# A change to a kernel

A Trainium2 kernel in Tile. Each change is traced through the code before it is run; then its result is given, and at the end why.

## The inputs

From the reference program:

~~~python
D_MODEL = 1024
BATCH = 1
SEQ = 1024
DEPTH = 2
DEC_BATCH = 1
DEC_SEQ = 32
PAST_LEN = 256
CHUNK = 64
N_MIXERS = 2
N_SGU_LAYERS = (DEPTH + 1) // 2
N_POOL_LAYERS = DEPTH // 2
D_SGU = 2 * D_MODEL
SGU_GROUPS = 8
SGU_GROUP_DIM = D_SGU // SGU_GROUPS
SGU_LEN = 128
POOL_WINDOWS = (2, 4, 8, 16)
POOL_GROUPS = len(POOL_WINDOWS)
POOL_GROUP_DIM = D_MODEL // POOL_GROUPS
POOL_MAX_W = max(POOL_WINDOWS)
POOL_STATE = POOL_MAX_W - 1
D_FF = 4 * D_MODEL
N_MOD = 6
EPS = 1e-6
kernel_name = "hybrid_sgu_pool_stream_encoder_step"
_drawn_inputs = setup_inputs
def setup_inputs(seed: int = 0) -> dict:
    key = jax.random.key(seed)
    ks = jax.random.split(key, 20)
    f32 = jnp.float32
    nrm = lambda k, shape, s=1.0: (jax.random.normal(k, shape, f32) * s)
    return {
        "x_prompt": nrm(ks[0], (BATCH, SEQ, D_MODEL)),
        "x_sample": nrm(ks[1], (DEC_BATCH, DEC_SEQ, D_MODEL)),
        "cache_pool": nrm(ks[2], (N_POOL_LAYERS, DEC_BATCH, POOL_STATE, D_MODEL)),
        "c_prompt": nrm(ks[3], (BATCH, D_MODEL)),
        "c_sample": nrm(ks[4], (DEC_BATCH, D_MODEL)),
        "g_norm": 1.0 + nrm(ks[5], (DEPTH, 4, D_MODEL), 0.05),
        "w_ada": nrm(ks[6], (DEPTH, D_MODEL, N_MOD * D_MODEL), 0.5 * D_MODEL ** -0.5),
        "b_ada": nrm(ks[7], (DEPTH, N_MOD * D_MODEL), 0.02),
        "sgu_w_in": nrm(ks[8], (N_SGU_LAYERS, D_MODEL, 2 * D_SGU), D_MODEL ** -0.5),
        "sgu_g_v": 1.0 + nrm(ks[9], (N_SGU_LAYERS, D_SGU), 0.05),
        "sgu_w_s": nrm(ks[10], (N_SGU_LAYERS, SGU_GROUPS, SGU_LEN, SGU_LEN), SGU_LEN ** -0.5),
        "sgu_b_s": 1.0 + nrm(ks[11], (N_SGU_LAYERS, SGU_GROUPS, SGU_LEN), 0.1),
        "sgu_w_out": nrm(ks[12], (N_SGU_LAYERS, D_SGU, D_MODEL), D_SGU ** -0.5),
        "pool_w_grp": nrm(ks[13], (N_POOL_LAYERS, POOL_GROUPS, POOL_GROUP_DIM, POOL_GROUP_DIM), POOL_GROUP_DIM ** -0.5),
        "pool_scale": 1.0 + nrm(ks[14], (N_POOL_LAYERS, D_MODEL), 0.1),
        "ffn_w_up": nrm(ks[15], (DEPTH, D_MODEL, D_FF), D_MODEL ** -0.5),
        "ffn_w_down": nrm(ks[16], (DEPTH, D_FF, D_MODEL), D_FF ** -0.5),
    }
def setup_inputs(seed=0):
    import zlib
    import numpy as np
    out = dict(_drawn_inputs(seed))
    spreads = {}
    factors = {}
    for name, (base, spread) in spreads.items():
        noise = np.random.default_rng([zlib.crc32(name.encode()), seed]).standard_normal(out[name].shape)
        drawn = base * np.exp(spread * noise) if base else spread * noise
        out[name] = __import__('jax').numpy.asarray(drawn.astype(out[name].dtype))
    for name, factor in factors.items():
        out[name] = (out[name] * factor).astype(out[name].dtype)
    return out
~~~

## The kernel

This version passes the check below. Parts that the changes do not touch are left out, as marked.

~~~python
from collections import deque
from contextlib import ExitStack
import concourse.bass as bass
import concourse.tile as tile
from concourse import mybir
from concourse.masks import make_identity
from concourse._compat import with_exitstack
F32 = mybir.dt.float32
F32R = mybir.dt.float32r
AF = mybir.ActivationFunctionType
ALU = mybir.AluOpType
AX = mybir.AxisListType
P = 128
D = 1024
KB = D // P
SEQ = 1024
DEC = 32
SGU = 2048
FF = 4096
EPS = 1e-6
HALO = 16
NV = 2
TILES = [(0, 384, 0), (384, 384, 0), (768, 256, DEC)]
NT = len(TILES)
W_SLOTS = 16
RAW_SLOTS = 3
WINDOWS = (2, 4, 8, 16)
@with_exitstack
def tile_stream_encoder_step(
# ... lines 30 to 38 left out
    b_ada,
    sgu_w_in,
    sgu_g_v,
    sgu_w_s,
    sgu_b_s,
    sgu_w_out,
    pool_w_grp,
    pool_scale,
# ... lines 47 to 51 left out
    state_sgu_sample,
    state_pool_sample,
):
    nc = tc.nc
    act = nc.scalar.activation
    mm = nc.tensor.matmul
    time = {"pe": 0.0, "dve": 0.0}
    def tick(us):
        time["pe"] += us
        time["dve"] = max(time["dve"], time["pe"] - 3.0)
    def on_dve(op, fixed, rate):
        def run(out, *args, **kw):
            n = 1
            for k in out.shape[1:]:
                n *= k
            time["dve"] += fixed + n / rate
            return op(out, *args, **kw)
        return run
    tt = on_dve(nc.vector.tensor_tensor, 0.16, 930.0)
    stt = on_dve(nc.vector.scalar_tensor_tensor, 0.16, 840.0)
    ts = on_dve(nc.vector.tensor_scalar, 0.1, 930.0)
    def pool(name, **kw):
        return ctx.enter_context(tc.tile_pool(name=name, bufs=1, reuse_waits="tile", **kw))
    const = pool("const")
    work = pool("work")
    psum = pool("psum", space=bass.MemoryType.PSUM)
    dram = pool("dram", space=bass.MemoryType.DRAM)
    ncol = [p + s for _, p, s in TILES]
    segs = [
        [(0, p, 0)] + ([(p, s, 1)] if s else []) for _, p, s in TILES
    ]
    hh = [None] * NT
    hl = [None] * NT
    hs = const.tile([P, KB, 2 * DEC], F32R, name="hs")
    acc = [const.tile([P, KB, HALO + n], F32, name=f"acc{t}") for t, n in enumerate(ncol)]
    xd = [dram.tile([P, KB, n], F32, name=f"xd{t}") for t, n in enumerate(ncol)]
    vd = dram.tile([SEQ + DEC, SGU], F32, name="vd")
    LAST = [(0, 0, P), (P, 0, P), (ncol[-1] - P, P - DEC, DEC)]
    xtd = dram.tile([P, len(LAST), D], F32, name="xtd")
    ident = const.tile([P, P], F32, name="ident")
    make_identity(nc, ident)
    onesr = const.tile([P, P], F32R, name="ones")
    one = work.tile([P, 384], F32, tag="c", bufs=3, name="one")
    nc.vector.memset(one[:, :P], 1.0)
    nc.vector.tensor_copy(onesr, one[:, :P])
    ones = onesr.bitcast(F32)
    pick = const.tile([P, 64], F32, name="pick")
    nc.vector.memset(pick, 0.0)
    nc.vector.memset(pick[:, 31:32], 1.0)
    inv = const.tile([P, 16], F32, name="inv")
    epsT = const.tile([P, 1], F32, name="eps")
    nc.vector.memset(epsT, EPS * D / P)
    eps1 = const.tile([P, 1], F32, name="eps1")
    nc.vector.memset(eps1, EPS)
    for i in range(16):
        nc.vector.memset(inv[:, i : i + 1], 1.0 / (i + 1))
    def A(t, kb, c0=0, w=None):
        w = ncol[t] - c0 if w is None else w
        return acc[t][:, kb, HALO + c0 : HALO + c0 + w]
    def room(part, t, name, dtype=F32):
        return work.tile([P, KB, ncol[t]], dtype, tag=f"h{part}{t}", bufs=1, name=name)
    def ps_up(name):
        return psum.tile([P, 512], F32, tag="pu", bufs=2, name=name)
    def ps_dn(name):
        return psum.tile([P, 512], F32, tag="pd", bufs=3, name=name)
    def ps_ms(name):
        return psum.tile([P, 512], F32, tag="pm", bufs=3, name=name)
    def t_m(name):
        return work.tile([P, 384], F32, tag="m", bufs=3, name=name)
    def t_c(name):
        return work.tile([P, 384], F32, tag="c", bufs=3, name=name)
    def t_st(name):
        return work.tile([P, 4], F32, tag="st", bufs=6, name=name)
    def t_x(name, shape):
        return work.tile(shape, F32, tag="x3", bufs=3, name=name)
    def t_raw(name):
        return work.tile([P, 1024], F32, tag="raw", bufs=RAW_SLOTS, name=name)
# ... lines 129 to 139 left out
    for i, parts in enumerate(rows):
        n = sum(k for _, k in parts)
        raw = t_m(f"row{i}")
        at = 0
# ... lines 144 to 152 left out
        v = const.tile([P, n], F32, name=f"vec{i}")
        nc.vector.tensor_copy(v, pt[:, :n])
        vecs.append(v)
        if i == 2:
            csil = const.tile([P, KB, NV], F32, name="csil")
            nc.vector.tensor_copy(csil, pt[:, 64:80].rearrange("p (v k) -> p k v", v=NV))
            csil32 = work.tile([P, NV, 256], F32, tag="aa", bufs=1, name="csil32").rearrange(
# ... lines 160 to 167 left out
    def g_of(l, f):
        return gT[:, (l * 4 + f) * 8 : (l * 4 + f) * 8 + 8]
    ssx = const.tile([P, 9], F32, name="ssx")
    nc.vector.memset(ssx, 1.0)
    mod = const.tile([P, 2, 48, NV], F32, name="mod")
    coef = const.tile([P, 2, 4, NV, 8], F32, name="coef")
    stream = []
    witem = {}
    def add_w(key, ap, shape):
        stream.append(("w", key, ap, shape))
    def add_ada(l, j):
        sl, q = j // 2, j % 2
        stream.append(
            (
                "ada",
                (l, sl, q),
                w_ada[l][q * 512 : (q + 1) * 512, sl * 256 : (sl + 1) * 256].rearrange(
                    "(k p) f -> p k f", p=P
                ),
                (4, 256),
            )
        )
    def add_x(b):
        if b < 8:
            ap = x_prompt[0, b * P : (b + 1) * P, :]
        else:
            ap = x_sample[0]
        stream.append(("x", b, ap, None))
    def v_item(p, q):
        return (
            ("v", p, q),
            sgu_w_in[0][q * 256 : (q + 1) * 256, SGU + p * 512 : SGU + (p + 1) * 512].rearrange(
                "(k p) f -> p k f", p=P
            ),
            (2, 512),
        )
    def w_vpiece(p):
        for q in range(4):
            add_w(*v_item(p, q))
    def w_group(g):
        for k in range(2):
            f = 2 * g + k
            add_w(
                ("u", g, k),
                sgu_w_in[0][:, f * P : (f + 1) * P].rearrange("(k p) f -> p k f", p=P),
                (8, P),
            )
        for q in range(2):
            add_w(
                ("o", g, q),
                sgu_w_out[0][g * 256 : (g + 1) * 256, q * 512 : (q + 1) * 512].rearrange(
                    "(k p) d -> p k d", p=P
                ),
                (2, 512),
            )
    def w_chunk(n):
        l, c, _ = passes[n]
        for j in range(4):
            f = 4 * c + j
            add_w(
                ("up", n, j),
                ffn_w_up[l][:, f * P : (f + 1) * P].rearrange("(k p) f -> p k f", p=P),
                (8, P),
            )
        for q in range(4):
            add_w(
                ("dn", n, q),
                ffn_w_down[l][c * 512 : (c + 1) * 512, q * 256 : (q + 1) * 256].rearrange(
                    "(j p) d -> p j d", p=P
                ),
                (4, 256),
            )
    every = list(range(NT))
    passes = [(0, c, every) for c in range(6)]
    passes += [(0, c, [t]) for t in every for c in (6, 7)]
    passes += [(1, c, [t]) for t in every for c in (0, 1)]
    passes += [(1, c, every) for c in range(2, 8)]
    rest = []
    def some_ada(n):
        for _ in range(min(n, len(rest))):
            add_ada(*rest.pop(0))
    for b in range(3):
        add_x(b)
    for q in range(4):
        if q == 3:
            for b in range(3, 6):
# ... lines 254 to 256 left out
        for p in range(2):
            add_w(*v_item(p, q))
    first_ada = len(stream)
    for b in range(6, 9):
        add_x(b)
    rest += [(0, j) for j in range(16, 48)]
    some_ada(10)
    for p in range(2, 4):
        w_vpiece(p)
        some_ada(8)
    for g in range(8):
        w_group(g)
        if g > 0:
            some_ada(2)
    some_ada(99)
    rest += [(1, j) for j in (*range(8, 16), *range(8), *range(16, 48))]
    for n in range(len(passes)):
        w_chunk(n)
        if n > 0:
            some_ada(10)
    some_ada(99)
    worder = [s[1] for s in stream if s[0] == "w"]
    wpos = {k: i for i, k in enumerate(worder)}
    wdone = set()
    raws = {}
    loads = {}
    state = {"issued": 0, "next": 0, "raw": 0}
    deferred = []
    def in_raw(k):
        return not (stream[k][0] == "ada" and k < first_ada)
    def issue():
        while state["issued"] < len(stream):
            k = state["issued"]
            kind, key, ap, shape = stream[k]
            if in_raw(k):
                if state["raw"] == RAW_SLOTS:
# ... lines 293 to 295 left out
            else:
                r = work.tile([P, 1024], F32, tag="W", bufs=W_SLOTS, name=f"raw{k}")
            if kind == "x":
                nr = P if key < 8 else DEC
                i = nc.sync.dma_start(r[:nr, :], ap)
            else:
                i = nc.sync.dma_start(r.rearrange("p (a b) -> p a b", a=shape[0]), ap)
            raws[k] = r
            loads[key] = i.ins
            state["issued"] += 1
    def do_w(key, r):
        wh = work.tile([P, 1024], F32R, tag="W", bufs=W_SLOTS, name="wh_" + "_".join(map(str, key)))
        wl = work.tile([P, 1024], F32R, tag="W", bufs=W_SLOTS, name="wl_" + "_".join(map(str, key)))
        act(out=wh, in_=r, func=AF.Copy)
        tt(out=wl, in0=r, in1=wh.bitcast(F32), op=ALU.subtract)
        witem[key] = (wh, wl)
# ... lines 312 to 318 left out
        slot = {1: (0, 0), 2: (1, 1), 4: (2, 2), 5: (3, 3)}.get(which)
# ... lines 320 to 348 left out
        def fold():
            pb = ps_ms(f"adat{l}_{sl}")
            for h in range(2):
                nc.tensor.transpose(pb[:, h * P : (h + 1) * P], s[:, h * P : (h + 1) * P], ident)
            red = t_st(f"adar{l}_{sl}")
            nc.vector.tensor_reduce(
                out=red.rearrange("p (h m) -> p h m", h=2),
                in_=pb[:, :256].rearrange("p (h c m) -> p h m c", h=2, c=4)[:, :, 0:NV, :],
                op=ALU.add,
                axis=AX.X,
            )
            ada_finish(l, sl, red.rearrange("p (s h m) -> p s h m", s=1, h=2))
        deferred.append(fold)
    def do_ada(l, sl, q, r):
        if q == 0:
            ada_acc[0] = work.tile([P, NV, 256], F32, tag="aa", bufs=1, name=f"aa{l}_{sl}")
        aa = ada_acc[0]
# ... lines 366 to 395 left out
            def fold2():
                pb = ps_ms(f"adat{l}_{sl}")
                nc.tensor.transpose(pb[:, :P], s[:, :P], ident)
                ada_finish(
                    l,
                    sl - 3,
                    pb[:, :P].rearrange("p (v h m) -> p m h v", v=NV, h=2)[:, 0:4],
                )
            deferred.append(fold2)
        deferred.append(fold)
    def run_deferred():
        for _ in range(len(deferred)):
            deferred.pop(0)()
# ... lines 409 to 419 left out
        for half in range(2):
# ... lines 421 to 430 left out
    def stream_ready():
        k = state["next"]
        if k >= len(stream):
            return False
        if stream[k][0] == "w":
            i = wpos[stream[k][1]] - W_SLOTS // 2
            return i < 0 or worder[i] in wdone
        return True
    def stream_step():
        k = state["next"]
        kind, key, ap, shape = stream[k]
        issue()
        run_deferred()
        r = raws.pop(k)
        if kind == "w":
            do_w(key, r)
        elif kind == "ada":
            (do_ada_pe if k < first_ada else do_ada)(*key, r)
        else:
            do_x(key, r)
        state["next"] += 1
        if in_raw(k):
            state["raw"] -= 1
        issue()
    def need_w(key):
        while key not in witem:
            assert stream_ready(), key
            stream_step()
        return witem[key]
    def need_ada(l, which):
        k = max(i for i, s in enumerate(stream) if s[0] == "ada" and s[1] == (l, which * 4 + 3, 1))
        while state["next"] <= k:
            assert stream_ready()
            stream_step()
        run_deferred()
        run_deferred()
    def w_finish(key):
        wdone.add(key)
    fillers = deque()
    sticky = []
    turn = [0]
    gates = {}
    def pull(force=False):
        def open_(f):
            return force or gates.get(f[0], 0.0) <= time["pe"]
        if sticky:
            f = sticky[-1]
            if not open_(f):
                return False
            sticky.pop()
        else:
            ready = [f for f in list(fillers)[:2] if open_(f)]
            if not ready:
                return False
            turn[0] += 1
            f = ready[-1 if turn[0] % 3 == 2 else 0]
        try:
            step = next(f[1])
        except StopIteration:
            fillers.remove(f)
            return True
        if step is True:
            sticky.append(f)
        elif step is not False:
            gates[f[0]] = max(time["pe"], time["dve"]) + step
        return True
    def weave(streams=1):
        if streams:
            n = 0
            run_deferred()
            while n < streams and stream_ready():
                stream_step()
                n += 1
        while time["dve"] < time["pe"] and fillers:
            if not pull():
                break
    def finish(tag):
        while any(f[0] == tag for f in fillers):
            pull(True)
    def spread(t, ss, tag, out, dg):
        npr, nsm = TILES[t][1], TILES[t][2]
        blk = [(c * P, P) for c in range(npr // P)] + ([(npr, nsm)] if nsm else [])
        nb = len(blk)
        ms, r0, q = t_st(f"ms_{tag}"), t_st(f"r0_{tag}"), t_st(f"q_{tag}")
        ts(ms[:, :nb], ss[:, :nb], 1.0 / D, EPS, op0=ALU.mult, op1=ALU.add)
        act(out=r0[:, :nb], in_=ms[:, :nb], func=AF.Sqrt)
        nc.vector.reciprocal(out=r0[:, :nb], in_=r0[:, :nb])
        tt(out=q[:, :nb], in0=r0[:, :nb], in1=r0[:, :nb], op=ALU.mult)
        stt(out=q[:, :nb], in0=q[:, :nb], scalar=-0.5, in1=ms[:, :nb], op0=ALU.mult, op1=ALU.mult)
# ... lines 520 to 528 left out
    class Stat:
        def __init__(self, t, tag, split=True):
            self.t, self.tag, self.n, self.split = t, tag, ncol[t], split
        def square(self, k, src=None):
            if k == 0:
                self.sq = room("l", self.t, f"sq_{self.tag}")
            sq = self.sq
            w = 1 if src is None else 2
            act(
                out=sq[:, k, :] if w == 1 else sq[:, k : k + 2, :],
                in_=A(self.t, k) if w == 1 else src,
                func=AF.Square,
            )
            if w == 1:
                for j in [k - 1] if k < 7 else [6, 7]:
                    if j > 0:
                        tt(out=sq[:, 0, :], in0=sq[:, 0, :], in1=sq[:, j, :], op=ALU.add)
            else:
                for j in [k - 2] if k < 6 else [4, 6]:
                    if j > 0:
                        tt(out=sq[:, 0:2, :], in0=sq[:, 0:2, :], in1=sq[:, j : j + 2, :], op=ALU.add)
                if k == 6:
                    tt(out=sq[:, 0, :], in0=sq[:, 0, :], in1=sq[:, 1, :], op=ALU.add)
            if k + w == KB and self.split:
                self.parts = [
                    work.tile([P, 384], F32R, tag=g, bufs=3, name=f"s{g}_{self.tag}") for g in "cm"
                ]
                a, b = (x[:, : self.n] for x in self.parts)
                act(out=a, in_=sq[:, 0, :], func=AF.Identity, bias=epsT)
                stt(
                    out=b,
                    in0=sq[:, 0, :],
                    scalar=epsT,
                    in1=a.bitcast(F32),
                    op0=ALU.add,
                    op1=ALU.subtract,
                )
        def finish(self, out):
            n = self.n
            yield 1.2
            pn = ps_ms(f"pn_{self.tag}")
            for i, x in enumerate(self.parts):
                mm(pn[:, :n], onesr, x[:, :n], start=i == 0, stop=i == 1)
            tick(0.4)
            q = t_m(f"q_{self.tag}")[:, :n]
            r = work.tile([P, 384], F32, tag="rr", bufs=2, name=f"r_{self.tag}")[:, :n]
            act(out=r, in_=pn[:, :n], func=AF.Abs_reciprocal_sqrt, scale=1.0 / D)
            act(out=q, in_=r, func=AF.Square)
            yield 2.5
            stt(out=q, in0=pn[:, :n], scalar=-0.5 / D, in1=q, op0=ALU.mult, op1=ALU.mult)
            stt(out=r, in0=q, scalar=1.5, in1=r, op0=ALU.add, op1=ALU.mult)
            out.append(r)
            yield False
# ... lines 582 to 585 left out
        def load(k2):
            xos[k2] = t_x(f"xo_{tag}_{k2}", [P, 2, n])
            nc.sync.dma_start(xos[k2], xd[t][:, 2 * k2 : 2 * k2 + 2, :])
# ... lines 589 to 592 left out
        for half in range(2):
# ... lines 594 to 616 left out
    def modulate(st, l, cf, sh, keep=False):
        t = st.t
        got = []
        yield from st.finish(got)
        yield from apply(t, l, cf, sh, got[0])
    def apply(t, l, cf, sh, r, keep=False):
        hh[t] = room("h", t, f"hh{l}_{cf}_{t}", F32R)
        hl[t] = room("l", t, f"hl{l}_{cf}_{t}", F32R)
        for k in range(KB):
            for c0, w, v in segs[t]:
# ... lines 627 to 638 left out
                stt(
                    out=hl[t][:, k, c0 : c0 + w],
                    in0=a,
                    scalar=b,
                    in1=hh[t][:, k, c0 : c0 + w].bitcast(F32),
                    op0=ALU.add,
                    op1=ALU.subtract,
                )
            yield False
    def first_norm(t):
        n = ncol[t]
        nb = 3
        cp = t_c(f"r_h0_{t}")
        got = []
        yield from spread(t, ssx[:, 3 * t : 3 * t + nb], f"h0_{t}", got, cp)
        act(out=cp[:, :n], in_=got[0][:, :n], func=AF.Copy)
        yield "statistics"
        yield from apply(t, 0, 0, 0, cp, keep=True)
    def products(ps, n, terms):
        last = len(terms) - 1
        tick(3 * len(terms) * (0.004 + n / 2265.0))
        for i, (wh, wl, rh, rl) in enumerate(terms):
            mm(ps[:, :n], wh, rh, start=i == 0, stop=False)
            mm(ps[:, :n], wh, rl, start=False, stop=False)
            mm(ps[:, :n], wl, rh, start=False, stop=i == last)
    ssqv = const.tile([P, 9, 4], F32, name="ssqv")
    nc.vector.memset(ssqv, 1.0)
    def v_mm(ps, p, b, ks):
        if b < 8:
            t, c0, m = min(b // 3, 2), (b - 3 * min(b // 3, 2)) * P, P
        else:
            t, c0, m = 2, 256, DEC
        for k in ks:
            wh, wl = need_w(("v", p, k // 2))
            o = (k % 2) * 512
            if b == 8:
                a = hs[:, k, :]
                tick(0.46)
                mm(ps[: 2 * m, :], a, wh[:, o : o + 512], start=k == 0, stop=False)
                mm(ps[: 2 * m, :], a, wl[:, o : o + 512], start=False, stop=k == KB - 1)
                if k % 2 == 1:
                    w_finish(("v", p, k // 2))
                continue
            tick(0.69)
            a_h = hh[t][:, k, c0 : c0 + m]
            a_l = hl[t][:, k, c0 : c0 + m]
            mm(ps[:m, :], a_h, wh[:, o : o + 512], start=k == 0, stop=False)
            mm(ps[:m, :], a_h, wl[:, o : o + 512], start=False, stop=False)
            mm(ps[:m, :], a_l, wh[:, o : o + 512], start=False, stop=k == KB - 1)
    def v_end(ps, p, b):
        m = P if b < 8 else DEC
        vt = t_x(f"vt{p}_{b}", [P, 512])
        z = ps
        if b == 8:
            act(out=vt[:m, :], in_=ps[m : 2 * m, :], func=AF.Copy)
            tt(out=vt[:m, :], in0=vt[:m, :], in1=ps[:m, :], op=ALU.add)
            z = vt
        act(out=vt[:m, :], in_=z[:m, :], func=AF.Gelu_apprx_tanh)
        act(out=ps[:m, :], in_=vt[:m, :], func=AF.Square, accum_out=ssqv[:m, b, p : p + 1])
        nc.sync.dma_start(vd[b * P : b * P + m, p * 512 : (p + 1) * 512], vt[:m, :])
    def statistics(h):
        while next(h) != "statistics":
            pass
    def stream_to(kind, key):
        k = max(i for i, s in enumerate(stream) if s[0] == kind and s[1] == key)
        while state["next"] <= k:
            stream_step()
        run_deferred()
    early = [(0, 0), (0, 1), (0, 2), (1, 0), (1, 1)]
    early_ps = [(ps_dn if i < 3 else ps_up)(f"pv{p}_{b}") for i, (p, b) in enumerate(early)]
    h0, h1, h2 = (first_norm(t) for t in range(NT))
    stream_to("x", 2)
    statistics(h0)
    stream_to("ada", (0, 0, 1))
    for q in range(4):
        stream_to("w", ("v", 0, q))
        next(h0)
        stream_to("w", ("v", 1, q))
        next(h0)
        if q < 2:
            stream_to("ada", (0, q + 1, 1))
# ... lines 720 to 726 left out
        for ps, (p, b) in zip(early_ps, early):
            v_mm(ps, p, b, (2 * q, 2 * q + 1))
    for h in (h0, h1):
        for _ in h:
            pass
    for ps, (p, b) in zip(early_ps, early):
        v_end(ps, p, b)
    for _ in h2:
        pass
    nc.vector.tensor_copy(hs[:, :, 0:DEC], hh[NT - 1][:, :, 256 : 256 + DEC])
    nc.vector.tensor_copy(hs[:, :, DEC:], hl[NT - 1][:, :, 256 : 256 + DEC])
    rv = const.tile([P, 9], F32, name="rv")
    rms = const.tile([P, 9, 2], F32, name="rms")
    def v_rms(t):
        c = slice(3 * t, 3 * t + 3)
        x, m, q = rv[:, c], rms[:, c, 0], rms[:, c, 1]
        nc.vector.tensor_reduce(out=x, in_=ssqv[:, c, :], op=ALU.add, axis=AX.X)
        ts(m, x, 1.0 / SGU, EPS, op0=ALU.mult, op1=ALU.add)
        act(out=x, in_=m, func=AF.Sqrt)
        nc.vector.reciprocal(out=x, in_=x)
        tt(out=q, in0=x, in1=x, op=ALU.mult)
        stt(out=q, in0=q, scalar=-0.5, in1=m, op0=ALU.mult, op1=ALU.mult)
        stt(out=x, in0=q, scalar=1.5, in1=x, op0=ALU.add, op1=ALU.mult)
# ... lines 750 to 752 left out
    for p, b in v_order:
        ps = ps_dn(f"pv{p}_{b}")
        v_mm(ps, p, b, range(KB))
        v_end(ps, p, b)
        if p == 2 and b < NT:
            with tc.issue_after(loads[("v", 2, 3)]):
                nc.sync.dma_start(xd[b], acc[b][:, :, HALO:])
        if p == 3 and b % 3 == 2:
            v_rms(b // 3)
        weave()
    def sgu_state():
        for q in range(4):
            vs = t_x(f"vst{q}", [P, 512])
            nc.sync.dma_start(vs[:DEC, :], vd[SEQ : SEQ + DEC, q * 512 : (q + 1) * 512])
            gb = t_x(f"gvb{q}", [P, 512])
            nc.sync.dma_start(
                gb[:DEC, :], sgu_g_v[0, q * 512 : (q + 1) * 512].partition_broadcast(DEC)
            )
            stt(
                out=vs[:DEC, :],
                in0=vs[:DEC, :],
                scalar=rv[:DEC, 8:9],
                in1=gb[:DEC, :],
                op0=ALU.mult,
                op1=ALU.mult,
            )
            nc.sync.dma_start(state_sgu_sample[0, 0, :, q * 512 : (q + 1) * 512], vs[:DEC, :])
            yield False
    fillers.append(("state", sgu_state()))
    pending = []
    def flush():
        while pending:
            pending.pop(0)()
    def t_hid(kind, name):
        return work.tile([P, 384], F32R, tag="h" + kind, bufs=5 if kind == "h" else 4, name=name)
    def split(dst_hi, dst_lo, src, n):
        act(out=dst_hi[:, :n], in_=src[:, :n], func=AF.Copy)
        tt(out=dst_lo[:, :n], in0=src[:, :n], in1=dst_hi[:, :n].bitcast(F32), op=ALU.subtract)
    def accumulate(t, d, ps, first):
        n = ncol[t]
        if first:
            act(out=A(t, d), in_=ps[:, :n], func=AF.Copy)
        else:
            tt(out=A(t, d), in0=A(t, d), in1=ps[:, :n], op=ALU.add)
    def up_terms(wkey, t):
        wh, wl = need_w(wkey)
        return [
            (wh[:, k * P : (k + 1) * P], wl[:, k * P : (k + 1) * P], hh[t][:, k, :], hl[t][:, k, :])
            for k in range(KB)
        ]
    sgu_stack = ExitStack()
    sgu = sgu_stack.enter_context(tc.tile_pool(name="sgu", bufs=1, reuse_waits="tile"))
    def sgu_group(g):
        raw = sgu.tile([P, P], F32, tag="ws", bufs=1, name=f"ws{g}")
        nc.sync.dma_start(raw, sgu_w_s[0, g])
        bb = sgu.tile([P, P], F32, tag="bs", bufs=2, name=f"bs{g}")
        nc.sync.dma_start(bb, sgu_b_s[0, g].partition_broadcast(P))
        pt = ps_ms(f"wsT{g}")
        nc.tensor.transpose(pt[:, :P], raw, ident)
        wt = sgu.tile([P, P], F32, tag="wt", bufs=2, name=f"wt{g}")
        nc.vector.tensor_copy(wt, pt[:, :P])
        nc.vector.memset(wt[64:P, 0:64], 0.0)
        return wt, bb
    def sgu_item(g, t, wt, bb, after):
        n = ncol[t]
        col0, npr, nsm = TILES[t]
        nch = npr // P
        vl = t_x(f"vl{g}_{t}", [P, 3, 256])
        nc.sync.dma_start(
            vl[:, :nch, :],
            vd[col0 : col0 + npr, g * 256 : (g + 1) * 256].rearrange("(c p) d -> p c d", p=P),
        )
        if nsm:
            nc.sync.dma_start(vl[:nsm, nch, :], vd[SEQ : SEQ + nsm, g * 256 : (g + 1) * 256])
        wr = t_m(f"wr{g}_{t}")
        for c in range(nch):
            b = col0 // P + c
            ts(wr[:, c * P : (c + 1) * P], wt, rv[:, b : b + 1], None, op0=ALU.mult)
        if nsm:
            ts(wr[:nsm, npr : npr + nsm], wt[:nsm, :nsm], rv[:nsm, 8:9], None, op0=ALU.mult)
        hid = []
        def up(k):
            f = 2 * g + k
            ps = ps_up(f"pu{g}_{t}_{k}")
            products(ps, n, up_terms(("u", g, k), t))
            if t == NT - 1:
                w_finish(("u", g, k))
            u = t_m(f"u{g}_{t}_{k}")
            act(out=u[:, :n], in_=ps[:, :n], func=AF.Gelu_apprx_tanh)
            sp = ps_up(f"psp{g}_{t}_{k}")
            tick(0.24 * nch + 0.2)
            for c in range(nch):
                mm(
                    sp[:, c * P : (c + 1) * P],
                    vl[:, c, k * P : (k + 1) * P],
                    wr[:, c * P : (c + 1) * P],
                    start=True,
                    stop=True,
                )
            if nsm:
                mm(
                    sp[:, npr : npr + nsm],
                    vl[:nsm, nch, k * P : (k + 1) * P],
                    wr[:nsm, npr : npr + nsm],
                    start=True,
                    stop=True,
                )
            s = t_m(f"s{g}_{t}_{k}")
            stt(
                out=s[:, :npr].rearrange("p (c j) -> p c j", j=P),
                in0=sp[:, :npr].rearrange("p (c j) -> p c j", j=P),
                scalar=gvT[:, f : f + 1],
                in1=bb.unsqueeze(1).broadcast_to([P, nch, P]),
                op0=ALU.mult,
                op1=ALU.add,
            )
            if nsm:
                stt(
                    out=s[:, npr : npr + nsm],
                    in0=sp[:, npr : npr + nsm],
                    scalar=gvT[:, f : f + 1],
                    in1=bb[:, :nsm],
                    op0=ALU.mult,
                    op1=ALU.add,
                )
            tt(out=s[:, :n], in0=s[:, :n], in1=u[:, :n], op=ALU.mult)
            a, b = t_hid("h", f"ush{g}_{t}_{k}"), t_hid("l", f"usl{g}_{t}_{k}")
            split(a, b, s, n)
            hid.append((a, b))
        def down():
            for d in range(KB):
                ps = ps_dn(f"po{g}_{t}_{d}")
                wh, wl = need_w(("o", g, d // 4))
                terms = []
                for k in range(2):
                    o = k * 512 + (d % 4) * P
                    a, b = hid[k]
                    terms.append((wh[:, o : o + P], wl[:, o : o + P], a[:, :n], b[:, :n]))
                products(ps, n, terms)
                accumulate(t, d, ps, g == 0)
                if d == 0 and after is not None:
                    st = Stat(t, f"rs_{t}")
                if after is not None:
                    st.square(d)
                if t == NT - 1 and d % 4 == 3:
                    w_finish(("o", g, d // 4))
                weave(d % 2)
            if after is not None:
                after(st)
        up(0)
        weave()
        flush()
        up(1)
        weave()
        pending.append(down)
    def ffn_item(p, t, after):
        l, c, tiles = passes[p]
        last = t == tiles[-1]
        n = ncol[t]
        hid = []
        def up(j):
            ps = ps_up(f"pf{l}_{c}_{t}_{j}")
            products(ps, n, up_terms(("up", p, j), t))
            if last:
                w_finish(("up", p, j))
            r = t_m(f"r{l}_{c}_{t}_{j}")
            act(out=r[:, :n], in_=ps[:, :n], func=AF.Relu)
            a, b = t_hid("h", f"fh{l}_{c}_{t}_{j}"), t_hid("l", f"fl{l}_{c}_{t}_{j}")
            act(out=r[:, :n], in_=r[:, :n], func=AF.Square)
            split(a, b, r, n)
            hid.append((a, b))
        def down():
            for d in range(KB):
                ps = ps_dn(f"pg{l}_{c}_{t}_{d}")
                wh, wl = need_w(("dn", p, d // 2))
                terms = []
                for j in range(4):
                    o = j * 256 + (d % 2) * P
                    a, b = hid[j]
                    terms.append((wh[:, o : o + P], wl[:, o : o + P], a[:, :n], b[:, :n]))
                products(ps, n, terms)
                accumulate(t, d, ps, c == 0)
                if d == 0 and after is not None:
                    st = Stat(t, f"rf{l}_{t}", l == 0 or t < NT - 1)
                if after is not None:
                    st.square(d)
                    if l == 1 and t == NT - 1:
                        scale_last(d)
                        if d > 0:
                            turn_last(d - 1)
                if last and d % 2 == 1:
                    w_finish(("dn", p, d // 2))
                weave(d % 2)
            if after is not None:
                after(st)
        for j in range(4):
            up(j)
            weave()
            if j == 0:
                flush()
        pending.append(down)
    last_ps = {}
    def scale_last(d):
        t = NT - 1
        if d == 0:
            last_ps["x"] = room("h", 0, "xlast").rearrange("p k n -> p (k n)").rearrange(
                "p (b d) -> p b d", d=D
            )
            for i, (_, r0, nr) in enumerate(LAST):
                nc.sync.dma_start(last_ps["x"][r0 : r0 + nr, i, :], xtd[r0 : r0 + nr, i, :])
        for c0, w, v in segs[t]:
            a = A(t, d, c0, w)
            act(out=a, in_=a, func=AF.Copy, scale=coef[:, 1, 3, v, d : d + 1])
    def turn_last(d):
        half = d // 4
        for i, (c0, _, _) in enumerate(LAST):
            if d % 4 == 0:
                take = ps_up if half == 0 and i < 2 else (ps_ms if half == 0 or i < 2 else ps_dn)
                last_ps[(i, half)] = take(f"yT{i}_{half}")
            nc.tensor.transpose(
                last_ps[(i, half)][:, (d % 4) * P : (d % 4 + 1) * P], A(NT - 1, d, c0, P), ident
            )
    def mix_to_ffn(st, l):
        t = st.t
        out = []
        need_ada(l, 2)
        yield from residual(st, l, 1, f"r1_{l}_{t}", out)
        if l == 1 and t == NT - 1:
            yield 0.5
            for i, (c0, r0, nr) in enumerate(LAST):
                for half in range(2):
                    pt = ps_ms(f"xt{i}_{half}")
                    tick(0.5)
                    for k in range(4):
                        nc.tensor.transpose(
                            pt[:, k * P : (k + 1) * P], A(t, 4 * half + k, c0, P), ident
                        )
                    xt = t_x(f"xt{i}_{half}", [P, 512])
                    act(out=xt[r0 : r0 + nr, :], in_=pt[r0 : r0 + nr, :], func=AF.Copy)
                    d = slice(half * 512, half * 512 + 512)
                    nc.sync.dma_start(xtd[r0 : r0 + nr, i, d], xt[r0 : r0 + nr, :])
                    yield False
        need_ada(l, 4)
        yield from modulate(out[0], l, 2, 3)
    def to_ffn0(st):
        fillers.append((f"ffn0_{st.t}", mix_to_ffn(st, 0)))
    groups = {}
    u_order = [(g, t) for g in range(6) for t in range(NT)]
    u_order += [(g, t) for t in range(NT) for g in (6, 7)]
    for g, t in u_order:
        if t == 0:
            groups[g] = sgu_group(g)
        sgu_item(g, t, *groups[g], to_ffn0 if g == 7 else None)
    sgu_stack.close()
    late = pool("late")
    pool_ext = {}
    def to_pool(st):
        t = st.t
        n = ncol[t]
        npr, nsm = TILES[t][1], TILES[t][2]
        def run():
            need_ada(0, 5)
# ... lines 1015 to 1019 left out
            r = got[0]
            if nsm:
                ext = t_m("ext")
                pool_ext["e"] = ext.rearrange("p (k c) -> p k c", k=KB)
                for half in range(2):
                    cr = t_x(f"cache{half}", [P, 512])
                    nc.sync.dma_start(cr[:15, :], cache_pool[0, 0, :, half * 512 : (half + 1) * 512])
                    pt = ps_ms(f"cacheT{half}")
                    for i in range(4):
# ... lines 1029 to 1031 left out
                        )
                    nc.vector.tensor_copy(
                        pool_ext["e"][:, half * 4 : half * 4 + 4, 1:16],
                        pt[:, :64].rearrange("p (a b) -> p a b", a=4)[:, :, 0:15],
                    )
                nc.vector.memset(pool_ext["e"][:, :, 0:1], 0.0)
                yield False
            for k in range(KB):
# ... lines 1040 to 1128 left out
            for g in range(4):
                yield 0.5
                tick(8 * (0.01 + n / 1220.0))
                if g % 2 == 0:
                    wg = work.tile([P, 2, 256], F32, tag="aa", bufs=1, name=f"wg{t}_{g}")
                else:
                    wg = late.tile([P, 2, 256], F32, tag="wg", bufs=1, name=f"wg{t}_{g}")
                nc.sync.dma_start(wg, pool_w_grp[0, g].rearrange("(k p) d -> p k d", p=P))
                pss = []
                for e in range(2):
                    ps = ps_dn(f"pp{t}_{g}_{e}")
                    for k in range(2):
                        mm(ps[:, :n], wg[:, k, e * P : (e + 1) * P], A(t, 2 * g + k), start=k == 0, stop=k == 1)
                    pss.append(ps)
                for e in range(2):
                    d = 2 * g + e
                    act(out=A(t, d), in_=pss[e][:, :n], func=AF.Copy, scale=pscale[:, d : d + 1])
                    sp.square(d)
            yield from mix_to_ffn(sp, 1)
        fillers.append((f"ffn1_{t}", run()))
    def run_ffn(l, after):
        for p, (pl, c, tiles) in enumerate(passes):
            if pl != l:
                continue
            for t in tiles:
                if c == 0:
                    finish(f"ffn{l}_{t}")
                ffn_item(p, t, after if c == 7 else None)
    run_ffn(0, to_pool)
    def to_out(st):
        t = st.t
        col0, npr, nsm = TILES[t]
        blocks = [
            (c * P, P, y_prompt[0, col0 + c * P : col0 + (c + 1) * P, :]) for c in range(npr // P)
        ]
        if nsm:
            blocks.append((npr, nsm, y_sample[0]))
        def last():
            turn_last(KB - 1)
            pn = ps_dn("pn_last")
            nb = len(LAST)
            for i, (c0, _, _) in enumerate(LAST):
                mm(
                    pn[:, 2 * i : 2 * i + 2],
# ... lines 1173 to 1179 left out
            act(out=r, in_=sums, func=AF.Abs_reciprocal_sqrt, bias=eps1, scale=1.0 / D)
            ts(ms, sums, 1.0 / D, EPS, op0=ALU.mult, op1=ALU.add)
            tt(out=q, in0=r, in1=r, op=ALU.mult)
            stt(out=q, in0=q, scalar=-0.5, in1=ms, op0=ALU.mult, op1=ALU.mult)
            stt(out=r, in0=q, scalar=1.5, in1=r, op0=ALU.add, op1=ALU.mult)
            xt = last_ps["x"]
            dsts = [dst for _, _, dst in blocks]
            for i, (_, r0, nr) in enumerate(LAST):
                rows = slice(r0, r0 + nr)
                for half in range(2):
                    d = slice(half * 512, half * 512 + 512)
# ... lines 1191 to 1200 left out
        def run():
            need_ada(1, 5)
            if t == NT - 1:
                yield from last()
                return
            yield from residual(st, 1, 3, f"r2_1_{t}", [], store=False, stat=False)
            yield 0.5
            for c0, w, dst in blocks:
                tick(1.0)
                yo = t_raw(f"yo{t}_{c0}")
                for half in range(2):
                    pt = ps_ms(f"yT{t}_{c0}_{half}")
                    for i in range(4):
                        nc.tensor.transpose(pt[:w, i * P : (i + 1) * P], A(t, half * 4 + i, c0, w), ident)
                    act(out=yo[:w, half * 512 : (half + 1) * 512], in_=pt[:w, :], func=AF.Copy)
                nc.sync.dma_start(dst, yo[:w, :])
                yield False
# ... lines 1218 to 1222 left out
_INS = [
# ... lines 1224 to 1227 left out
_OUTS = [
# ... lines 1229 to 1234 left out
def kernel(**inputs):
# ... lines 1236 to 1244 left out
    for name in _INS:
        a = _np.ascontiguousarray(inputs[name])
        arrays[f"in_{name}_dram"] = a
        args.append(
            nc.dram_tensor(
# ... lines 1250 to 1252 left out
    for i, (shape, dtype) in enumerate(_OUTS):
        dt = _mybir.dt.from_np(_np.dtype(dtype))
        args.append(nc.dram_tensor(f"out_{i}_dram", shape, dt, kind="ExternalOutput").ap())
# ... lines 1256 to 1260 left out
~~~

## The check

Each version is built for the chip and then run in the instruction-level simulator with its race detector on. The run must end, and the outputs must be finite and agree with the reference within bounds. A version can fail by a data race, a semaphore race, a deadlock, NaN or inf, wrong values, a read of memory that it has not written, or a refusal by the build. The simulator fills memory that was never written with NaN and refuses most reads of bytes that still belong to an earlier tile. Tile gives a tile its slot at its first write; tiles of one tag take their slots in the order in which the code first writes them, while other ready work may be reordered; a deadlock over slots is found when the kernel is built.

## Change 1, to the kernel above

~~~diff
--- before.py
+++ after.py
@@ -58,7 +58,7 @@
     time = {"pe": 0.0, "dve": 0.0}
     def tick(us):
         time["pe"] += us
-        time["dve"] = max(time["dve"], time["pe"] - 3.0)
+        time["dve"] = max(time["dve"], time["pe"] - 4.0)
     def on_dve(op, fixed, rate):
         def run(out, *args, **kw):
             n = 1
@@ -82,7 +82,6 @@
     ]
     hh = [None] * NT
     hl = [None] * NT
-    hs = const.tile([P, KB, 2 * DEC], F32R, name="hs")
     acc = [const.tile([P, KB, HALO + n], F32, name=f"acc{t}") for t, n in enumerate(ncol)]
     xd = [dram.tile([P, KB, n], F32, name=f"xd{t}") for t, n in enumerate(ncol)]
     vd = dram.tile([SEQ + DEC, SGU], F32, name="vd")
@@ -204,22 +203,24 @@
     def w_vpiece(p):
         for q in range(4):
             add_w(*v_item(p, q))
-    def w_group(g):
-        for k in range(2):
-            f = 2 * g + k
-            add_w(
-                ("u", g, k),
-                sgu_w_in[0][:, f * P : (f + 1) * P].rearrange("(k p) f -> p k f", p=P),
-                (8, P),
-            )
+    def w_groups(gs):
+        for g in gs:
+            for k in range(2):
+                f = 2 * g + k
+                add_w(
+                    ("u", g, k),
+                    sgu_w_in[0][:, f * P : (f + 1) * P].rearrange("(k p) f -> p k f", p=P),
+                    (8, P),
+                )
         for q in range(2):
-            add_w(
-                ("o", g, q),
-                sgu_w_out[0][g * 256 : (g + 1) * 256, q * 512 : (q + 1) * 512].rearrange(
-                    "(k p) d -> p k d", p=P
-                ),
-                (2, 512),
-            )
+            for g in gs:
+                add_w(
+                    ("o", g, q),
+                    sgu_w_out[0][g * 256 : (g + 1) * 256, q * 512 : (q + 1) * 512].rearrange(
+                        "(k p) d -> p k d", p=P
+                    ),
+                    (2, 512),
+                )
     def w_chunk(n):
         l, c, _ = passes[n]
         for j in range(4):
@@ -238,10 +239,11 @@
                 (4, 256),
             )
     every = list(range(NT))
-    passes = [(0, c, every) for c in range(6)]
-    passes += [(0, c, [t]) for t in every for c in (6, 7)]
-    passes += [(1, c, [t]) for t in every for c in (0, 1)]
-    passes += [(1, c, every) for c in range(2, 8)]
+    passes = [(0, c, [t]) for t in every for c in (0, 1)]
+    passes += [(0, c, every) for c in range(2, 5)]
+    passes += [(0, c, [t]) for t in every for c in (5, 6, 7)]
+    passes += [(1, c, [t]) for t in every for c in (0, 1, 2)]
+    passes += [(1, c, every) for c in range(3, 8)]
     rest = []
     def some_ada(n):
         for _ in range(min(n, len(rest))):
@@ -264,16 +266,17 @@
     for p in range(2, 4):
         w_vpiece(p)
         some_ada(8)
-    for g in range(8):
-        w_group(g)
-        if g > 0:
-            some_ada(2)
-    some_ada(99)
     rest += [(1, j) for j in (*range(8, 16), *range(8), *range(16, 48))]
+    groups = [(g, g + 1) for g in range(0, 8, 2)]
+    for i, gs in enumerate(groups):
+        w_groups(gs)
+        if i < 3:
+            some_ada((6, 8, 8)[i])
+    wide = [n for n, (l, _, tiles) in enumerate(passes) if len(tiles) > 1]
     for n in range(len(passes)):
         w_chunk(n)
-        if n > 0:
-            some_ada(10)
+        if n in wide:
+            some_ada(8 if passes[n][0] == 0 else 2)
     some_ada(99)
     worder = [s[1] for s in stream if s[0] == "w"]
     wpos = {k: i for i, k in enumerate(worder)}
@@ -468,7 +471,6 @@
         wdone.add(key)
     fillers = deque()
     sticky = []
-    turn = [0]
     gates = {}
     def pull(force=False):
         def open_(f):
@@ -479,11 +481,9 @@
                 return False
             sticky.pop()
         else:
-            ready = [f for f in list(fillers)[:2] if open_(f)]
-            if not ready:
+            f = next((f for f in list(fillers)[:2] if open_(f)), None)
+            if f is None:
                 return False
-            turn[0] += 1
-            f = ready[-1 if turn[0] % 3 == 2 else 0]
         try:
             step = next(f[1])
         except StopIteration:
@@ -672,7 +672,7 @@
             wh, wl = need_w(("v", p, k // 2))
             o = (k % 2) * 512
             if b == 8:
-                a = hs[:, k, :]
+                a = hs[k // 4][:, k % 4, :]
                 tick(0.46)
                 mm(ps[: 2 * m, :], a, wh[:, o : o + 512], start=k == 0, stop=False)
                 mm(ps[: 2 * m, :], a, wl[:, o : o + 512], start=False, stop=k == KB - 1)
@@ -733,8 +733,15 @@
         v_end(ps, p, b)
     for _ in h2:
         pass
-    nc.vector.tensor_copy(hs[:, :, 0:DEC], hh[NT - 1][:, :, 256 : 256 + DEC])
-    nc.vector.tensor_copy(hs[:, :, DEC:], hl[NT - 1][:, :, 256 : 256 + DEC])
+    hs = []
+    for half in range(2):
+        x = work.tile([P, 384], F32R, tag="rr", bufs=2, name=f"hs{half}")[:, : 8 * DEC].rearrange(
+            "p (k n) -> p k n", k=4
+        )
+        ks = slice(4 * half, 4 * half + 4)
+        nc.vector.tensor_copy(x[:, :, 0:DEC], hh[NT - 1][:, ks, 256 : 256 + DEC])
+        nc.vector.tensor_copy(x[:, :, DEC:], hl[NT - 1][:, ks, 256 : 256 + DEC])
+        hs.append(x)
     rv = const.tile([P, 9], F32, name="rv")
     rms = const.tile([P, 9, 2], F32, name="rms")
     def v_rms(t):
@@ -784,7 +791,7 @@
         while pending:
             pending.pop(0)()
     def t_hid(kind, name):
-        return work.tile([P, 384], F32R, tag="h" + kind, bufs=5 if kind == "h" else 4, name=name)
+        return work.tile([P, 384], F32R, tag="h" + kind, bufs=5, name=name)
     def split(dst_hi, dst_lo, src, n):
         act(out=dst_hi[:, :n], in_=src[:, :n], func=AF.Copy)
         tt(out=dst_lo[:, :n], in0=src[:, :n], in1=dst_hi[:, :n].bitcast(F32), op=ALU.subtract)
@@ -805,34 +812,42 @@
     def sgu_group(g):
         raw = sgu.tile([P, P], F32, tag="ws", bufs=1, name=f"ws{g}")
         nc.sync.dma_start(raw, sgu_w_s[0, g])
-        bb = sgu.tile([P, P], F32, tag="bs", bufs=2, name=f"bs{g}")
+        bb = sgu.tile([P, P], F32, tag="bs", bufs=3, name=f"bs{g}")
         nc.sync.dma_start(bb, sgu_b_s[0, g].partition_broadcast(P))
         pt = ps_ms(f"wsT{g}")
         nc.tensor.transpose(pt[:, :P], raw, ident)
-        wt = sgu.tile([P, P], F32, tag="wt", bufs=2, name=f"wt{g}")
+        wt = sgu.tile([P, P], F32, tag="wt", bufs=3, name=f"wt{g}")
         nc.vector.tensor_copy(wt, pt[:, :P])
         nc.vector.memset(wt[64:P, 0:64], 0.0)
         return wt, bb
-    def sgu_item(g, t, wt, bb, after):
+    def sgu_item(gs, t, mix, after):
         n = ncol[t]
         col0, npr, nsm = TILES[t]
         nch = npr // P
-        vl = t_x(f"vl{g}_{t}", [P, 3, 256])
-        nc.sync.dma_start(
-            vl[:, :nch, :],
-            vd[col0 : col0 + npr, g * 256 : (g + 1) * 256].rearrange("(c p) d -> p c d", p=P),
-        )
-        if nsm:
-            nc.sync.dma_start(vl[:nsm, nch, :], vd[SEQ : SEQ + nsm, g * 256 : (g + 1) * 256])
-        wr = t_m(f"wr{g}_{t}")
-        for c in range(nch):
-            b = col0 // P + c
-            ts(wr[:, c * P : (c + 1) * P], wt, rv[:, b : b + 1], None, op0=ALU.mult)
-        if nsm:
-            ts(wr[:nsm, npr : npr + nsm], wt[:nsm, :nsm], rv[:nsm, 8:9], None, op0=ALU.mult)
         hid = []
-        def up(k):
+        vls, wrs = {}, {}
+        def inputs(g):
+            wt, _ = mix[g]
+            vl = vls[g] = t_x(f"vl{g}_{t}", [P, 3, 256])
+            nc.sync.dma_start(
+                vl[:, :nch, :],
+                vd[col0 : col0 + npr, g * 256 : (g + 1) * 256].rearrange("(c p) d -> p c d", p=P),
+            )
+            if nsm:
+                nc.sync.dma_start(
+                    vl[:nsm, nch, :], vd[SEQ : SEQ + nsm, g * 256 : (g + 1) * 256]
+                )
+            wr = wrs[g] = t_m(f"wr{g}_{t}")
+            for c in range(nch):
+                b = col0 // P + c
+                ts(wr[:, c * P : (c + 1) * P], wt, rv[:, b : b + 1], None, op0=ALU.mult)
+            if nsm:
+                ts(wr[:nsm, npr : npr + nsm], wt[:nsm, :nsm], rv[:nsm, 8:9], None, op0=ALU.mult)
+        def up(g, k):
             f = 2 * g + k
+            if k == 0:
+                inputs(g)
+            vl, wr, bb = vls[g], wrs[g], mix[g][1]
             ps = ps_up(f"pu{g}_{t}_{k}")
             products(ps, n, up_terms(("u", g, k), t))
             if t == NT - 1:
@@ -881,29 +896,29 @@
             hid.append((a, b))
         def down():
             for d in range(KB):
-                ps = ps_dn(f"po{g}_{t}_{d}")
-                wh, wl = need_w(("o", g, d // 4))
+                ps = ps_dn(f"po{gs[0]}_{t}_{d}")
                 terms = []
-                for k in range(2):
-                    o = k * 512 + (d % 4) * P
-                    a, b = hid[k]
+                for j, (a, b) in enumerate(hid):
+                    wh, wl = need_w(("o", gs[j // 2], d // 4))
+                    o = (j % 2) * 512 + (d % 4) * P
                     terms.append((wh[:, o : o + P], wl[:, o : o + P], a[:, :n], b[:, :n]))
                 products(ps, n, terms)
-                accumulate(t, d, ps, g == 0)
+                accumulate(t, d, ps, gs[0] == 0)
                 if d == 0 and after is not None:
                     st = Stat(t, f"rs_{t}")
                 if after is not None:
                     st.square(d)
                 if t == NT - 1 and d % 4 == 3:
-                    w_finish(("o", g, d // 4))
+                    for g in gs:
+                        w_finish(("o", g, d // 4))
                 weave(d % 2)
             if after is not None:
                 after(st)
-        up(0)
-        weave()
-        flush()
-        up(1)
-        weave()
+        for j in range(4):
+            up(gs[j // 2], j % 2)
+            weave()
+            if j == 0:
+                flush()
         pending.append(down)
     def ffn_item(p, t, after):
         l, c, tiles = passes[p]
@@ -996,13 +1011,10 @@
         yield from modulate(out[0], l, 2, 3)
     def to_ffn0(st):
         fillers.append((f"ffn0_{st.t}", mix_to_ffn(st, 0)))
-    groups = {}
-    u_order = [(g, t) for g in range(6) for t in range(NT)]
-    u_order += [(g, t) for t in range(NT) for g in (6, 7)]
-    for g, t in u_order:
-        if t == 0:
-            groups[g] = sgu_group(g)
-        sgu_item(g, t, *groups[g], to_ffn0 if g == 7 else None)
+    for gs in groups:
+        mix = {g: sgu_group(g) for g in gs}
+        for t in range(NT):
+            sgu_item(gs, t, mix, to_ffn0 if gs == groups[-1] else None)
     sgu_stack.close()
     late = pool("late")
     pool_ext = {}
@@ -1152,6 +1164,7 @@
                 continue
             for t in tiles:
                 if c == 0:
+                    flush()
                     finish(f"ffn{l}_{t}")
                 ffn_item(p, t, after if c == 7 else None)
     run_ffn(0, to_pool)
~~~

### Trace

1. The hunks in order.
   - `tick`: the clamp goes from 3.0 to 4.0; host-side scheduling model only.
   - `hs`: the const tile of 8*64*4 = 2048 bytes is removed.
   - `w_groups`: items of a group pair are u,u,u,u,o,o,o,o, on tag `W`.
   - `passes`: widths change in both layers.
   - Ada placement: 6, 8, 8 after SGU pairs, 8 after wide layer-0 passes, 2 after wide layer-1 passes.
   - `pull`: with none sticky, always the first open filler of two.
   - `v_mm`: reads `hs[k // 4][:, k % 4, :]`; `hs` becomes two tiles of tag `rr` (2 slots).
   - `t_hid`: `hl` gets 5 slots.
   - SGU: `bs` and `wt` get 3 slots; `sgu_item` handles two groups with four hidden pairs; `vl` (tag `x3`) and `wr` (tag `m`) are made per group.
   - Drive loop over pairs; `flush()` before `finish`.

2. Are the new `hs` tiles written before they are read? Early pairs are `(0, 0)` to `(1, 1)`, so b is at most 1 or 2 and the b == 8 branch is not entered. `hs = []` and both copies follow `for _ in h2: pass`, before the `v_order` loop. Each view is 256 columns as k=4, n=64; copies fill 0:32 and 32:64. k=0 gives tile 0 row 0, k=4 gives tile 1 row 0, k=7 gives tile 1 row 3. The lhsT is [128, 64] F32R and the output `ps[:64, :]`, as `2 * m` says. All bytes read are written, under the same closure name.

3. Can the two `rr` slots be claimed while `hs` lives? The printed `rr` user is `Stat.finish`, which belongs to fillers made after the last SGU pair. The first filler is appended after the v loop, so every b == 8 read is emitted before. Part of `spread` is left out, but its calls in `first_norm` end before `hs`. There is no cycle: `r_rs_0` waits only for earlier matmuls.

4. Do the weight assertions hold? `stream_ready` wants the item eight places earlier in `wdone`. The v items take positions 0 to 15; u00 at 16 wants v20 at 8, o00 at 20 wants v30 at 12, both finished by the b == 8 blocks of p=2 and p=3. For pair (2,3), u20 at 24 wants u00: finished at `t == NT - 1`. After `up` j=0, `flush` runs the old down, which finishes o00, o10 at d=3 and o01, o11 at d=7. Then o20 at 28 wants o00: done. Use order o(g0,0), o(g1,0), then the second halves matches stream order.

   FFN pass 0, up 0 wants u60: done. Its dn 0 wants o60, finished by the flushed down. Later chunks are eight items each; dn(p,0) wants dn(p-1,0), which the flush before or inside pass p finishes. The 16 slots hold eight hi/lo pairs.

5. Ada counts. Layer 0 has 32 in `rest`: 10+8+8+6 = 32. Layer 1 then gives 8+8 (j 8..15, 0..7), three wide layer-0 passes take 24 (j 16..39), and layer-1 passes c=3..6 take 8 (j 40..47). Nothing remains for c=7. Every batch is even, so q 0 and q 1 are never parted by weights.

   `need_ada(1, 4)` wants j 39, directly after chunk (0,4). Pool fillers start after (0,7,[0]), whose weights lie beyond it. `need_ada(1, 5)` and the bare `coef[:, 1, 3, ...]` in `scale_last` want j 47, after chunk (1,6); chunk (1,7) was streamed past it, and each `stream_step` runs the deferred folds. These reads come after their writers. The inside of `do_ada` is partly left out and is not relied on.

6. Does the single `aa` slot collide? `wg{t}_{g}` uses tag `aa`, and ada now also comes in layer 1. j 40 follows chunk (1,3), whose dn 3 wants dn 3 of pass (1,2,[2]). That lies after `finish("ffn1_2")`, which ran before (1,0,[2]). So all `wg` tiles are emitted and read first. On the other side j 39 is consumed before (0,5,[0]) starts. No accumulator is open while `wg` takes the slot.

7. Hidden tiles. At the new item's j=0 the old item holds four `hh` and four `hl`; the fifth of each goes to the new one, then `flush` reads the old four. Five slots suffice. `hid` is (g0,0),(g0,1),(g1,0),(g1,1), and `gs[j // 2]` with `(j % 2) * 512` selects the matching rows. `gs[0] == 0` makes only the first pair overwrite `acc`, after the `xd` store was emitted.

8. Tag `m`, three slots. In the last pair, `Stat.parts` holds one from the flush. At up(g0,1): `wr`, part, `u`; `s` is written after the `sp` matmuls, which free `wr`. At up(g1,0): the new `wr`, `u`, `s` and possibly the part make four. Is this a cycle? The part is freed by the `pn` matmul, which needs only its two parts and a `pm` bank; it does not depend on `s`. The later `q` tile is not needed for that release. It is ready work that may move ahead, so this is a stall at worst.

9. SGU inputs. `vl[g0]` is read at j=0,1 and `vl[g1]` at j=2,3; the first is free when the second loads. `mix` builds both groups first; `wt3` waits for `wt0`, whose last reader is the `ts` of t=2, emitted already. `ws` with one slot is freed by its transpose. All `vd` rows and `rv` are written by the end of the v loop.

10. `flush()` before `finish`: at (0,0,[0]) it runs the down of pair (6,7), t=2, which appends `ffn0_2`; `finish("ffn0_0")` then forces the sticky filler or, with none sticky, the first. The new `sq` uses tag `hl{t}`, whose readers, all ups of tile t among them, are emitted before the down. `hh[t]` is replaced only in that tile's filler. With single-tile passes, `acc[t]` is overwritten only after `ffn{l}_{t}` has finished. The pool halo lines are left out; `pull` now favours the older filler, as halo order would want.

11. Space in bytes, printed tiles, SGU phase. Const: 35328 (acc) + about 3800. Work: 67584 + 65536 + 12288 + 9216 (m, c) + 15360 (hh, hl) + 9216 (x3) + 3072 + 2048 + 192 = 184512. SGU: 512+1536+1536 = 3584. About 227200 in all, against 226700 before and 229376 physical. The Trainium skill's SBUF page gives about 208 KiB after scratch, which the earlier version already exceeds, so that reserve is not what binds here. Net growth is -2048+1536+1024 = 512; after `sgu_stack.close()` it is -512. Left-out tiles leave a small risk.

12. Weighing. No fault was found. The riskiest new access is the b == 8 read of `hs` from recycled `rr` slots, closed by the filler being appended only after the v loop. Next come the tag `m` pressure and the 512 bytes of growth. The forecast is that the version builds and gives the right values.

Verdict before the run: it passes the check (chance of passing: 82 in 100).

### Result

The version passed the check.

## Why change 1 passed

A near version deadlocked:

~~~text
DeadlockException: Deadlock detected!
Tile wg0_3_13299 (needed by I-13300, InstDMACopy from kernel.py::1148) is waiting for a slot of tag 'wg' of pool 'late' (bufs=1); all of that tag's slots are held by wg0_1_12934.
Tile wg0_0_12876 (needed by I-12877, InstDMACopy from kernel.py::1148) is waiting for a slot of tag 'aa' of pool 'work' (bufs=1); all of that tag's slots are held by aa1_22_10385.
Tile fh0_6_2_1_13149 (needed by I-13152, InstActivation from kernel.py::796) is waiting for a slot of tag 'hh' of pool 'work' (bufs=5); all of that tag's slots are held by fh0_5_2_0_12584, fh0_5_2_1_12789, fh0_5_2_2_12827, fh0_5_2_3_12865, fh0_6_2_0_12923.
[cut]
~~~

From that version to this one:

~~~diff
--- before.py
+++ after.py
@@ -272,10 +272,10 @@
         w_groups(gs)
         if i < 3:
-            some_ada((0, 12, 12)[i])
+            some_ada((6, 8, 8)[i])
     wide = [n for n, (l, _, tiles) in enumerate(passes) if len(tiles) > 1]
     for n in range(len(passes)):
         w_chunk(n)
         if n in wide:
-            some_ada(9 if passes[n][0] == 0 else 2)
+            some_ada(8 if passes[n][0] == 0 else 2)
     some_ada(99)
     worder = [s[1] for s in stream if s[0] == "w"]
~~~

The place most easily broken is the single `aa` slot. `do_ada` opens an `aa` tile at `q == 0` and that slice's second half comes with q 1, while `wg{t}_{g}` for even g wants the same slot. What decides the case is where the odd-numbered half lands in the stream.

In the near version, 10+8+8+0+12+12 = 50 halves of `rest` are queued before the FFN: the 32 of layer 0 that `rest` holds (j 16..47) and 18 of layer 1, through j 17. `some_ada(9 ...)` after the three wide layer-0 passes then takes j 18..26, 27..35 and 36..44. The last batch ends on j 44, which is slice 22 with q 0. Its partner j 45 waits behind chunk (1,3), which lies behind the pool work. The message shows exactly this: `wg0_0_12876` waits for `aa`, held by `aa1_22_10385`. The `wg0_3` and `fh0_6_2_1` waits are the same jam seen from other tags.

In the passing version, `(6, 8, 8)` ends at layer 1's j 7, with j 16..47 left. Three batches of 8 end at j 39, a completed slice. The halves j 40..47 follow in pairs after chunks (1,3) to (1,6), past every `wg`. The odd 9 is the fault: with 12, 12 and batches of 8 the last batch would end at j 41, also a completed slice (not run).

The rule comes from the code and the message.

On a chip. No chip run of this version is shown, and a pass in the simulator leaves that open.

The trace in hindsight. The forecast was right. Steps 5 and 6 decided it: every ada batch is even, so no accumulator is open while `wg` takes the slot. Their counts recompute: 10+8+8+6 = 32, 8+8, 24, 8.

Step 3 is false in "fillers made after the last SGU pair": `ffn0_0` is appended by the down of pair (6,7), t=0, flushed inside the item of t=1. The step still closes, since that is after the v loop.

The pass settles the doubts over space in step 11, where left-out tiles remained, and over slot order in step 8, which rested on ready work moving ahead and on the partly left-out `residual`. Step 10 left the pool halo to unseen lines, and step 3 left part of `spread`.

To carry over. When a change re-batches a stream whose items come in halves sharing one accumulator slot, list the index at which each batch ends. Check that no half is left open across a phase that takes the same slot.
